# A change to a kernel

A Trainium2 kernel in Tile. Each change is traced through the code before it is run; then its result is given, and at the end why.

## The inputs

From the reference program:

~~~python
D_MODEL = 1024
BATCH = 1
SEQ = 512
DEPTH = 1
GRID_W = 64
CTX_LEN = 256
RET_HEADS = 4
RET_QK_DIM = 256
RET_V_DIM = 512
RET_CHUNK = 128
CONV_DIM = D_MODEL
CONV_WIDTH = 31
D_FF = 2816
ROPE_BASE = 10000.0
EPS = 1e-6
N_MOD = 9
RET_QK_W = RET_HEADS * RET_QK_DIM
RET_V_W = RET_HEADS * RET_V_DIM
K0 = RET_QK_W
V0 = 2 * RET_QK_W
G0 = V0 + RET_V_W
C0 = G0 + RET_V_W
GA0 = C0 + 2 * CONV_DIM
GB0 = GA0 + D_MODEL
IN_WIDTH = GB0 + D_MODEL
IN_SPLITS = (K0, V0, G0, C0, GA0, GB0)
kernel_name = 'hybrid_retention_conformer_dit'
F32 = jnp.float32
_first_inputs = setup_inputs
_narrow_inputs = setup_inputs
~~~

The reference program's inputs, by name, type and shape:

~~~text
x: float32 [1, 512, 1024]
c: float32 [1, 1024]
ctx: float32 [1, 256, 1024]
c_ctx: float32 [1024]
w_mod: float32 [1, 1024, 9216]
b_mod: float32 [1, 9216]
norm_ffn1: float32 [1, 1024]
w_ffn1_in: float32 [1, 1024, 5632]
w_ffn1_out: float32 [1, 2816, 1024]
norm_mix: float32 [1, 1024]
w_in: float32 [1, 1024, 10240]
ret_decay_f: float32 [1, 4]
ret_decay_b: float32 [1, 4]
ret_gn_w: float32 [1, 2048]
w_ret_out: float32 [1, 2048, 1024]
conv_w: float32 [1, 31, 1024]
conv_b: float32 [1, 1024]
conv_ln_w: float32 [1, 1024]
conv_ln_b: float32 [1, 1024]
w_conv_out: float32 [1, 1024, 1024]
w_out: float32 [1, 1024, 1024]
norm_ffn2: float32 [1, 1024]
w_ffn2_in: float32 [1, 1024, 5632]
w_ffn2_out: float32 [1, 2816, 1024]
final_norm: float32 [1024]
~~~

## The kernel

This version passes the check below.

~~~python
from contextlib import ExitStack
import numpy as np
import concourse.bass as bass
import concourse.tile as tile
from concourse import mybir
from concourse.masks import make_identity
from concourse._compat import with_exitstack
F32 = mybir.dt.float32
F32R = mybir.dt.float32r
BF16 = mybir.dt.bfloat16
AF = mybir.ActivationFunctionType
ALU = mybir.AluOpType
P = 128
D = 1024
KT = D // P
L = 512
LC = 256
DFF = 2816
NJ = DFF // P
GROUPS = ((0, 8), (8, 7), (15, 7))
GROUPS1 = ((0, 4), (4, 4), (8, 4), (12, 3), (15, 3), (18, 4))
STEPS_IN = (0, 2, 2, 6, 6, 8)
STEPS_OUT = (8, 6, 6, 6, 6, 0)
LA = L + LC
H = LA // 2
NH = 4
DV = 512
CW = 31
PAD = CW // 2
GRID_W = 64
EPS = 1e-6
ROPE_BASE = 10000.0
V_N1, V_NM, V_N2, V_FN, V_CB, V_LW, V_LB, V_GN, V_CW, V_BM = 0, 8, 16, 24, 32, 40, 48, 56, 72, 72 + 248
V_ALL = V_BM + 72
SX = 896
HALVES = (slice(0, 256), slice(256, 512))
SC = 640
CONV_AT = ((0, 1, 2), (3, 4), (5, 6), (7,))
MOD_STEPS = (
    [(2, b) for b in range(8)]
    + [(i, b) for b in range(8) for i in (3, 4)]
    + [(5, b) for b in range(8)]
    + [(i, b) for b in range(8) for i in (6, 7)]
    + [(8, b) for b in range(8)]
)
HOME = {"hx": "right1", "th": "left1", "tl": "left1", "wy": "left1", "sg": "left1", "wm": "left1"}
HOME.update({t: "left2" for t in ("gx", "gc", "y", "sx", "sc")})
HOME.update({t: "right2" for t in ("h", "o")})
@with_exitstack
def hybrid_layer_kernel(ctx: ExitStack, tc: tile.TileContext, a: dict, out: bass.AP):
    nc = tc.nc
    cp = ctx.enter_context(tc.tile_pool(name="cp", bufs=1))
    sp = ctx.enter_context(tc.tile_pool(name="sp", bufs=1))
    pp = ctx.enter_context(tc.tile_pool(name="pp", bufs=8, space=bass.MemoryType.PSUM))
    dp = ctx.enter_context(tc.tile_pool(name="dp", bufs=1, space=bass.MemoryType.DRAM))
    count = [0]
    pools = {}
    def open_pool(key, side):
        pools[key] = tc.alloc_tile_pool(name=key, bufs=1, side=side, reuse_waits="tile")
    def t_(shape, dt, tag, bufs=1):
        count[0] += 1
        pool = pools[HOME[tag.rstrip("0123456789")]] if tag.rstrip("0123456789") in HOME else sp
        return pool.tile(list(shape), dt, tag=tag, name=f"{tag}_{count[0]}", bufs=bufs)
    def tmp(shape=(P, 512), dt=F32):
        return t_(shape, dt, "t", 6)
    def ps(shape=(P, 512)):
        count[0] += 1
        return pp.tile(list(shape), F32, tag="ps", name=f"ps_{count[0]}")
    def f32(ap):
        return ap.bitcast(F32)
    def raw_tile(shape):
        return t_(shape, F32, "wraw", 4)
    def unit(src, n=1024):
        raw = raw_tile((P, n))
        nc.sync.dma_start(raw, src)
        hi = t_((P, n), F32R, "wh", 4)
        nc.scalar.copy(hi, raw)
        lo = t_((P, n), F32R, "wl", 4)
        nc.vector.tensor_sub(lo, raw, f32(hi))
        return hi, lo
    def units(src, n=1024):
        return [unit(src[:, i * n:(i + 1) * n], n) for i in range(2)]
    def mm3(o, w, x, first, last):
        nc.tensor.matmul(o, w[0], x[0], start=first, stop=False)
        nc.tensor.matmul(o, w[0], x[1], start=False, stop=False)
        nc.tensor.matmul(o, w[1], x[0], start=False, stop=last)
    def col(w, k, c=P):
        return w[0][:, k * c:(k + 1) * c], w[1][:, k * c:(k + 1) * c]
    def proj(o, w, xs, ks=None, c=slice(None)):
        n = len(xs)
        for k in range(n) if ks is None else ks:
            mm3(o, col(w, k), (xs[k][0][:, c], xs[k][1][:, c]), k == 0, k == n - 1)
    cs = cp.tile([P, KT, 2], F32, name="cs")
    nc.sync.dma_start(cs, a["ccT"])
    open_pool("right1", "right")
    open_pool("left1", "left")
    hx = [t_((P, LA), F32, f"hx{b}") for b in range(KT)]
    xs, cx = slice(0, L), slice(L, LA)
    vec = cp.tile([P, V_ALL], F32, name="vec")
    nc.gpsimd.dma_start(vec, a["vecs"])
    ccrow = [t_((P, D), F32, tag) for tag in ("kh", "kl")]
    crow = [raw_tile((P, D)) for _ in range(2)]
    for v in range(2):
        nc.vector.memset(crow[v], 0.0)
        nc.sync.dma_start(crow[v][0:1, :], a["cc"][:, v * D:(v + 1) * D])
    rope = cp.tile([P, 144], F32, name="rope")
    ident = cp.tile([P, P], F32, name="ident")
    make_identity(nc, ident)
    ident_h = cp.tile([P, P], F32, name="ident_h")
    nc.vector.tensor_scalar_mul(ident_h, ident, -0.5)
    ones = cp.tile([P, P], F32, name="ones")
    nc.vector.memset(ones, 1.0)
    epsb = cp.tile([P, 1], F32, name="epsb")
    nc.vector.memset(epsb, EPS)
    nc.scalar.activation(cs, cs, AF.Silu)
    first = tmp((P, P))
    nc.gpsimd.memset(first, 0.0)
    nc.gpsimd.memset(first[0:1, :], 1.0)
    ccps = []
    for v in range(2):
        nc.scalar.activation(crow[v][0:1, :], crow[v][0:1, :], AF.Silu)
        for i in range(2):
            pb, c = ps(), slice(512 * i, 512 * i + 512)
            nc.tensor.matmul(pb, first, crow[v][:, c], start=True, stop=True)
            ccps.append((ccrow[v][:, c], pb))
    mx = cp.tile([P, 72], F32, name="mx")
    mc = cp.tile([P, 40], F32, name="mc")
    dots = cp.tile([P, KT, 2, 2], F32, name="dots")
    rtags = [f"{t}{i}" for i in range(8) for t in ("th", "tl")]
    def first_mods(b):
        raw = [[t_((P, 512), F32, rtags[(4 * b + 2 * i + n) % 16]) for n in range(2)] for i in range(2)]
        for i in range(2):
            for n in range(2):
                nc.sync.dma_start(raw[i][n], a["w_mod0"][2 * b + i, :, n * 512:(n + 1) * 512])
        pm = ps()
        for k in range(KT):
            nc.tensor.matmul(pm[0:2, 0:P], cs[:, k, :], raw[0][k // 4][:, k % 4 * P:(k % 4 + 1) * P],
                             start=k == 0, stop=k == KT - 1)
        row = tmp()
        nc.vector.tensor_copy(row[0:2, 0:P], pm[0:2, 0:P])
        nc.tensor.transpose(pm[:, P:P + 2], row[0:2, 0:P], ident[0:2, 0:2])
        for n in range(2):
            c = slice(n * 512, (n + 1) * 512)
            nc.vector.scalar_tensor_tensor(tmp((P, 512), BF16), raw[1][n], 1.0, ccrow[0][:, c], ALU.mult, ALU.mult,
                                           accum_out=dots[:, b, 0, n:n + 1])
            m = tmp()
            nc.gpsimd.tensor_mul(m, raw[1][n], ccrow[1][:, c])
            nc.scalar.activation(m, m, AF.Copy, accum_out=dots[:, b, 1, n:n + 1])
        nc.vector.tensor_scalar(ab1[:, 0, b, :], pm[:, P:P + 2], bm1[:, 8 + b:9 + b], vec[:, V_N1 + b:V_N1 + b + 1],
                                ALU.add, ALU.mult)
        shift(slice(b, b + 1), 0)
    def shift(bs, v):
        t = ab1[:, 1, bs, v]
        nc.vector.tensor_add(t, dots[:, bs, v, 0], dots[:, bs, v, 1])
        nc.vector.tensor_add(t, t, vec[:, V_BM + bs.start:V_BM + bs.stop])
    def mods(n):
        i, b = MOD_STEPS[n]
        raw = t_((P, D), F32, "wm", 2)
        nc.gpsimd.dma_start(raw, a["w_mod"][n])
        j = 8 * i + b
        for v, dst in ((0, mx), (1, mc)):
            if v == 1 and i > 4:
                continue
            junk = tmp((P, D), BF16)
            nc.vector.scalar_tensor_tensor(
                junk, raw, 1.0, ccrow[v], ALU.mult, ALU.mult, accum_out=dst[:, j:j + 1])
    ab1 = cp.tile([P, 2, 8, 2], F32, name="ab1")
    deriv = {"x1": ab1[:, :, :, 0], "c1": ab1[:, :, :, 1]}
    def scale_shift(key, src, sc, sh, nrm, b, n=1):
        if key not in deriv:
            deriv[key] = cp.tile([P, 2, 8], F32, name=f"ab_{key}")
        t = deriv[key][:, :, b:b + n]
        j = 8 * sc + b
        nc.vector.tensor_add(t[:, 0, :], src[:, j:j + n], bm1[:, j:j + n])
        nc.vector.tensor_mul(t[:, 0, :], t[:, 0, :], vec[:, nrm + b:nrm + b + n])
        j = 8 * sh + b
        nc.vector.tensor_add(t[:, 1, :], src[:, j:j + n], vec[:, V_BM + j:V_BM + j + n])
    gnh = cp.tile([P, 16], F32, name="gnh")
    nc.vector.tensor_scalar_mul(gnh, vec[:, V_GN:V_GN + 16], -0.5)
    bm1 = cp.tile([P, 72], F32, name="bm1")
    nc.vector.tensor_scalar_add(bm1, vec[:, V_BM:V_BM + 72], 1.0)
    def gate_vec(key, src, i, half):
        t = cp.tile([P, 8], F32, name=f"g_{key}")
        nc.vector.tensor_add(t, src[:, 8 * i:8 * i + 8], vec[:, V_BM + 8 * i:V_BM + 8 * i + 8])
        if half:
            nc.vector.tensor_scalar_mul(t, t, 0.5)
        return t
    def square_sum(acc, src, b):
        if b == 0:
            nc.scalar.activation(acc, src, AF.Square)
            return None
        sq = tmp()[:, :src.shape[-1]]
        if b == KT - 1:
            nc.vector.tensor_mul(sq, src, src)
            return sq
        nc.scalar.activation(sq, src, AF.Square)
        nc.vector.tensor_add(acc, acc, sq)
    def rstd_sum(acc, sq, c):
        n = c.stop - c.start
        nt = n // P
        pv = ps()
        for i in range(nt):
            o = pv[:, 2 * i:2 * i + 2]
            nc.tensor.matmul(o, acc[:, c.start + i * P:c.start + (i + 1) * P], ones[:, 0:2], start=True, stop=False)
            nc.tensor.matmul(o, sq[:, i * P:(i + 1) * P], ones[:, 0:2], start=False, stop=True)
        v = tmp((P, 2, 4))
        y = v[:, 1, :nt]
        rsqrt(y, v[:, 0, :nt], pv[:, 0:2 * nt:2], 1.0 / D)
        dg = tmp()
        for i in range(nt):
            nc.vector.tensor_scalar_mul(dg[:, i * P:(i + 1) * P], ident_h, y[:, i:i + 1])
        return dg[:, :n]
    def rstd_bcast(dg):
        pr = ps()
        n = dg.shape[-1]
        nc.tensor.matmul(pr[:, :n], ones, dg, start=True, stop=True)
        return pr[:, :n]
    def preload_sqrt():
        nc.scalar.activation(tmp((P, 1)), epsb, AF.Sqrt)
    def rsqrt(y, var, src, scale):
        n = y.shape[-1]
        w = tmp((P, 8))
        root, w = w[:, 0:n], w[:, 4:4 + n]
        nc.scalar.activation(root, src, AF.Sqrt, scale=scale, bias=epsb)
        nc.vector.tensor_scalar(var, src, scale, EPS, ALU.mult, ALU.add)
        nc.vector.reciprocal(root, root)
        for i in range(n):
            c = slice(i, i + 1)
            nc.vector.scalar_tensor_tensor(w[:, c], root[:, c], var[:, c], root[:, c], ALU.mult, ALU.mult)
        nc.vector.scalar_tensor_tensor(y, w, -3.0, root, ALU.add, ALU.mult)
    def norm_mod(src, pr, t, b, hi, lo):
        v = tmp()[:, :src.shape[-1]]
        sh = t[:, 1, b:b + 1]
        nc.vector.scalar_tensor_tensor(v, src, t[:, 0, b:b + 1], pr, ALU.mult, ALU.mult)
        nc.scalar.activation(hi, v, AF.Identity, bias=sh)
        nc.vector.scalar_tensor_tensor(lo, v, sh, f32(hi), ALU.add, ALU.subtract)
    def norm_mods(src, pr, t, dst, c, blocks=range(KT)):
        for b in blocks:
            norm_mod(src[b][:, c], pr, t, b, dst[b][0][:, c], dst[b][1][:, c])
    def split(hi, lo, src):
        nc.scalar.copy(hi, src)
        nc.vector.tensor_sub(lo, src, f32(hi))
    def u_tiles():
        return [(t_((P, LA), F32R, f"uh{b}"), t_((P, LA), F32R, f"ul{b}")) for b in range(KT)]
    def part(us, c):
        return [(hi[:, c], lo[:, c]) for hi, lo in us]
    def ffn(w_in, w_out, u, tags, evac, head, tail):
        g = []
        def gated(j, pa, pb):
            s = tmp()
            nc.scalar.activation(s, pa, AF.Silu)
            nc.vector.tensor_mul(s, s, pb)
            hi, lo = t_((P, L), F32R, tags[2 * j]), t_((P, L), F32R, tags[2 * j + 1])
            split(hi, lo, s)
            g.append((hi, lo))
        for k0, nk in GROUPS:
            del g[:]
            j0 = 0
            if k0 == 0:
                for pw in head():
                    gated(j0, *pw)
                    j0 += 1
            for j in range(j0, nk):
                wa, wb = units(w_in[k0 + j])
                pa, pb = ps(), ps()
                proj(pa, wa, u)
                proj(pb, wb, u)
                gated(j, pa, pb)
            last = k0 + nk == NJ
            src = lambda mm: w_out[mm, :, 2 * k0 * P:2 * (k0 + nk) * P]
            for mm in range(2 if last else 4):
                w = units(src(mm), nk * P)
                for i in range(2):
                    px = ps()
                    proj(px, w[i], g)
                    evac(2 * mm + i, px, slice(0, L), last)
        w = units(src(2), nk * P) + units(src(3), nk * P)
        px = [ps() for _ in range(4)]
        for n, c in enumerate(HALVES):
            for i in range(4):
                proj(px[i][:, c], w[i], g, c=c)
                evac(4 + i, px[i][:, c], c, True)
                tail(4 * n + i)
    def weights(src, n=None):
        n = n or src.shape[-1]
        hi, lo = t_((P, n), F32R, "wh", 4), t_((P, n), F32R, "wl", 4)
        nc.scalar.copy(hi, src)
        nc.vector.tensor_sub(lo, src, f32(hi))
        return hi, lo
    def operands(kb):
        b1, b2 = hx[kb], hx[kb + 4]
        b11, b12, b21, b22 = b1[:, :H], b1[:, H:], b2[:, :H], b2[:, H:]
        ta, tb = t_((P, 2, H), F32, "sg", 4), t_((P, 2, H), F32, "sg", 4)
        nc.vector.tensor_sub(ta[:, 0, :], b11, b12)
        nc.vector.tensor_sub(ta[:, 1, :], b12, b22)
        nc.vector.tensor_sub(tb[:, 0, :], ta[:, 1, :], b11)
        nc.vector.tensor_add(tb[:, 1, :], b21, tb[:, 0, :])
        out = []
        for i, t in enumerate((ta, tb)):
            hi, lo = t_((P, 2, H), F32R, f"th{2 * kb + i}"), t_((P, 2, H), F32R, f"tl{2 * kb + i}")
            split(hi, lo, t)
            out += [(hi[:, n, :], lo[:, n, :]) for n in range(2)]
        return out
    def chunk(j, u, t, keep):
        r0, r1 = raw_tile((P, D)), raw_tile((P, D))
        nc.sync.dma_start(r0, a["w1i"][j, :, :D])
        nc.sync.dma_start(r1, a["w1i"][j, :, D:])
        q = D // 2
        a11, a12, a21, a22 = r0[:, :q], r0[:, q:], r1[:, :q], r1[:, q:]
        y = t_((P, q), F32, "wy")
        w0 = weights(r0)
        nc.vector.tensor_add(y, a21, a22)
        nc.vector.tensor_add(a21, a21, a11)
        w1 = weights(r1)
        w2 = weights(y)
        nc.vector.tensor_add(a11, y, a11)
        nc.vector.tensor_add(a12, a11, a12)
        w3 = weights(r0)
        lo_, hi_ = slice(0, H), slice(H, LA)
        pa, pb, pc, pd = (ps()[:, :H] for _ in range(4))
        def product(o, w, half, x, first):
            for k in range(4):
                ws = slice(half * q + k * P, half * q + (k + 1) * P)
                for n, (i, m) in enumerate(((0, 0), (0, 1), (1, 0))):
                    nc.tensor.matmul(o, w[i][:, ws], x[k][m], start=first and k == n == 0, stop=k == 3 and n == 2,
                                     skip_group_check=True)
        p1, p7 = tmp()[:, :H], tmp()[:, :H]
        s, c = t_((P, LA), F32, "sg", 4), t_((P, LA), F32, "sg", 4)
        product(pa, w0, 0, part(u[:4], lo_), True)
        nc.scalar.copy(p1, pa)
        product(pd, w1, 0, [x[1] for x in t], True)
        nc.scalar.copy(p7, pd)
        product(pa, w0, 1, part(u[4:], lo_), False)
        nc.scalar.activation(s[:, lo_], pa, AF.Silu)
        product(pd, w1, 1, [x[3] for x in t], False)
        product(pc, w2, 0, [x[0] for x in t], True)
        nc.vector.tensor_sub(p7, p7, pc)
        product(pb, w3, 0, [x[2] for x in t], True)
        nc.vector.tensor_add(p1, p1, pb)
        product(pc, w3, 1, part(u[4:], hi_), False)
        nc.vector.tensor_sub(c[:, lo_], pd, p1)
        nc.vector.tensor_sub(c[:, hi_], p7, p1)
        if not keep:
            nc.vector.tensor_add(s[:, hi_], p1, pc)
            nc.scalar.activation(s[:, hi_], s[:, hi_], AF.Silu)
            nc.vector.tensor_mul(s, s, c)
            return s
        nc.vector.tensor_mul(s[:, lo_], s[:, lo_], c[:, lo_])
        keep(s, lo_)
        nc.vector.tensor_add(s[:, hi_], p1, pc)
        nc.scalar.activation(s[:, hi_], s[:, hi_], AF.Silu)
        nc.vector.tensor_mul(s[:, hi_], s[:, hi_], c[:, hi_])
        keep(s, hi_)
    def ffn1(u):
        g = []
        def keep(j, s):
            hi, lo = t_((P, LA), F32R, f"hx{2 * j}"), t_((P, LA), F32R, f"hx{2 * j + 1}")
            split(hi, lo, s)
            g.append((hi, lo))
        def plain(pa, pb, pc):
            s = t_((P, LA), F32, "sg", 4)
            nc.scalar.activation(s[:, xs], pa, AF.Silu)
            nc.vector.tensor_mul(s[:, xs], s[:, xs], pb)
            nc.scalar.activation(s[:, cx], pc[:, 0, :], AF.Silu)
            nc.vector.tensor_mul(s[:, cx], s[:, cx], pc[:, 1, :])
            return s
        ux, uc = part(u, xs), part(u, cx)
        todo_g = [plain(*p) for p in start(ux, uc)]
        t = [operands(kb) for kb in range(4)]
        for j, s in enumerate(todo_g):
            keep(j, s)
        off = 0
        for gi, (k0, nk) in enumerate(GROUPS1):
            for j in range(2 if k0 == 0 else 0, nk):
                if k0 and j == nk - 1:
                    g.append((t_((P, LA), F32R, f"hx{2 * j}"), t_((P, LA), F32R, f"hx{2 * j + 1}")))
                    chunk(k0 + j, u, t, lambda s, c: split(g[-1][0][:, c], g[-1][1][:, c], s[:, c]))
                elif k0:
                    keep(j, chunk(k0 + j, u, t, None))
                if k0:
                    mod_step(STEPS_IN[gi] * (j + 1) // nk - STEPS_IN[gi] * j // nk)
                    continue
                wa, wb = units(a["w1i"][j])
                pa, pb, pc = ps(), ps(), ps((P, 2, LC))
                proj(pa, wa, ux)
                proj(pb, wb, ux)
                proj(pc[:, 0, :], wa, uc)
                proj(pc[:, 1, :], wb, uc)
                keep(j, plain(pa, pb, pc))
            n = 2 * nk * P
            last = k0 + nk == NJ
            gx_, gc_ = part(g, xs), part(g, cx)
            if last:
                h, hc = open_h()
            def out_units(mm):
                hi, lo = unit(a["w1o"][mm, :, off:off + n], n)
                return [(hi[:, i * n // 2:(i + 1) * n // 2], lo[:, i * n // 2:(i + 1) * n // 2]) for i in range(2)]
            for mm in () if last else range(4):
                mod_step(STEPS_OUT[gi] * (mm + 1) // 4 - STEPS_OUT[gi] * mm // 4)
                w = out_units(mm)
                px, pc = [ps() for _ in range(2)], [ps() for _ in range(2)]
                for ks in (range(nk - 1), (nk - 1,)) if mm == 0 else (range(nk),):
                    for i in range(2):
                        proj(px[i], w[i], gx_, ks)
                        proj(pc[i][:, :LC], w[i], gc_, ks)
                for i in range(2):
                    part_sum(2 * mm + i, px[i], pc[i][:, :LC])
            if last:
                w = [x for mm in range(4) for x in out_units(mm)]
                pc = [ps()[:, :LC] for _ in range(6)]
                for ks in (range(nk - 1), (nk - 1,)):
                    for i in range(6):
                        proj(pc[i], w[i], gc_, ks)
                        if ks[-1] == nk - 1:
                            evac1c(hc, i, pc[i])
                for i in (6, 7):
                    pc = ps()[:, :LC]
                    proj(pc, w[i], gc_)
                    evac1c(hc, i, pc)
                for i in range(4):
                    px = ps()
                    proj(px, w[i], gx_)
                    evac1(h, i, px, xs)
                    tail1(i - 4, h, hc)
                px = [ps() for _ in range(4)]
                for m, c in enumerate(HALVES):
                    for i in range(4):
                        proj(px[i][:, c], w[4 + i], gx_, c=c)
                        evac1(h, 4 + i, px[i][:, c], c)
                        tail1(4 * m + i, h, hc)
            off += n
            del g[:]
        return h
    whole, wholec = slice(0, L), slice(0, LC)
    def norm_start(b, c, pr, t, hi, lo):
        src = hx[b][:, c]
        v = tmp()[:, :src.shape[-1]]
        sh = t[:, 1, b:b + 1]
        nc.vector.scalar_tensor_tensor(v, src, t[:, 0, b:b + 1], pr, ALU.mult, ALU.mult)
        nc.scalar.activation(hi, v, AF.Identity, bias=sh)
        nc.vector.scalar_tensor_tensor(lo, v, sh, f32(hi), ALU.add, ALU.subtract)
        nc.scalar.activation(src, v, AF.Identity, bias=sh)
    def start(u, uc):
        for b in range(KT):
            nc.sync.dma_start(hx[b][:, xs], a["xT"][:, b, :])
        sq = [square_sum(acc, hx[b][:, xs], b) for b in range(KT)][-1]
        for o, pb in ccps:
            nc.scalar.copy(o, pb)
        w, px = [], [ps() for _ in range(4)]
        r1 = r1c = None
        done = [0, 0]
        def products(n, k1):
            for k in range(done[n], k1):
                for i in (2 * n, 2 * n + 1):
                    proj(px[i], w[i], u, (k,))
            done[n] = k1
        dg = rstd_sum(acc, sq, whole)
        for b in range(KT):
            first_mods(b)
            if b == 0:
                r1 = rstd_bcast(dg)
                w += units(a["w1i"][0])
            norm_start(b, xs, r1, deriv["x1"], *u[b])
            if b == 3:
                w += units(a["w1i"][1])
            if b == 5:
                for i in range(KT):
                    nc.sync.dma_start(hx[i][:, cx], a["ctxT"][:, i, :])
            if b >= 1:
                products(0, b - 1)
            if b >= 4:
                products(1, b - 2)
        sqc = [square_sum(accc, hx[j][:, cx], j) for j in range(KT)][-1]
        products(0, 7)
        dgc = rstd_sum(accc, sqc, wholec)
        products(1, 7)
        shift(slice(0, KT), 1)
        r1c = rstd_bcast(dgc)
        for b in range(KT):
            norm_start(b, cx, r1c, deriv["c1"], *uc[b])
        products(0, KT)
        products(1, KT)
        pc = [ps((P, 2, LC)) for _ in range(2)]
        for i in range(4):
            proj(pc[i // 2][:, i % 2, :], w[i], uc)
        nc.gpsimd.dma_start(rope, a["rope"])
        nc.gpsimd.dma_start(hdram[:, :, xs], a["xT"])
        nc.gpsimd.dma_start(hdram[:, :, cx], a["ctxT"])
        return [(px[0], px[1], pc[0]), (px[2], px[3], pc[1])]
    todo = list(range(len(MOD_STEPS)))
    hg = {key: cp.tile([P, 8], F32, name=f"g_{key}") for key in ("x1", "c1")}
    def mod_step(count):
        for _ in range(count):
            if todo:
                n = todo.pop(0)
                mods(n)
                if n < 8:
                    for key, src in (("x1", mx), ("c1", mc)):
                        nc.vector.tensor_scalar(hg[key][:, n:n + 1], src[:, 16 + n:17 + n],
                                                vec[:, V_BM + 16 + n:V_BM + 17 + n], 0.5, ALU.add, ALU.mult)
                if n == 23:
                    scale_shift("x2", mx, 4, 3, V_NM, 0, 8)
                    scale_shift("c2", mc, 4, 3, V_NM, 0, 8)
                if n == 31:
                    hg["x2"] = gate_vec("x2", mx, 5, False)
                if n == 47:
                    scale_shift("x3", mx, 7, 6, V_N2, 0, 8)
                if n == 55:
                    hg["x3"] = gate_vec("x3", mx, 8, True)
    def residual(dst, p, g, b):
        nc.vector.scalar_tensor_tensor(dst, p, g[:, b:b + 1], dst, ALU.mult, ALU.add)
    acc = t_((P, L), F32, "acc")
    accc = t_((P, LC), F32, "accc")
    hdram = dp.tile([P, KT, LA], F32, name="hdram")
    def part_sum(b, px, pc):
        r = t_((P, LA), F32, "sg", 4)
        nc.scalar.activation(r[:, xs], px, AF.Identity, scale=hg["x1"][:, b:b + 1])
        nc.scalar.activation(r[:, cx], pc, AF.Identity, scale=hg["c1"][:, b:b + 1])
        nc.gpsimd.dma_start(hdram[:, b, :], r, accum_op=ALU.add)
    def open_h():
        pools.pop("left1").release()
        open_pool("left2", "left")
        h = [t_((P, L), F32, f"gx{b}") for b in range(KT)]
        hc2 = [t_((P, 2, LC), F32, f"gc{i}") for i in range(4)]
        for i in range(4):
            nc.gpsimd.dma_start(hc2[i], hdram[:, 2 * i:2 * i + 2, cx])
        for b in range(KT):
            nc.gpsimd.dma_start(h[b], hdram[:, b, xs])
        return h, [hc2[b // 2][:, b % 2, :] for b in range(KT)]
    def evac1(h, b, p, c):
        residual(h[b][:, c], p, hg["x1"], b)
        st["sq", c.start] = square_sum(acc[:, c], h[b][:, c], b)
        nc.gpsimd.dma_start(hdram[:, b, c], h[b][:, c])
    def evac1c(hc, b, p):
        residual(hc[b], p, hg["c1"], b)
        st["sqc"] = square_sum(accc, hc[b], b)
    st = {}
    def tail1(n, h, hc):
        if n == -4:
            preload_sqrt()
            st["c"] = rstd_sum(accc, st["sqc"], wholec)
        if n == -3:
            st["rc"] = rstd_bcast(st["c"])
            u = u_tiles()
            st["u"], st["uc"] = part(u, xs), part(u, cx)
        if -3 <= n <= 0:
            norm_mods(hc, st["rc"], deriv["c2"], st["uc"], wholec, range(2 * n + 6, 2 * n + 8))
        if n == 4:
            st["a"] = rstd_sum(acc, st["sq", 0], HALVES[0])
        if n == 6:
            st["ra"] = rstd_bcast(st["a"])
        if n == 7:
            norm_mods(h, st["ra"], deriv["x2"], st["u"], HALVES[0], range(4))
    h = ffn1(u_tiles())
    pools.pop("right1").release()
    open_pool("right2", "right")
    lg = cp.tile([P, 8], F32, name="lg")
    s_ = cp.tile([P, 4, 8], F32, name="lg_s")
    dec = t_((P, 8), F32, "kl")
    nc.gpsimd.dma_start(dec, a["dec"].broadcast_to([P, 8]))
    az, e, sr, s2 = (s_[:, i, :] for i in range(4))
    nc.scalar.activation(az, dec, AF.Abs)
    nc.scalar.activation(e, az, AF.Exp, scale=-1.0)
    nc.vector.tensor_scalar_add(az, e, 2.0)
    nc.vector.reciprocal(az, az)
    nc.vector.tensor_mul(sr, e, az)
    nc.vector.tensor_mul(s2, sr, sr)
    nc.vector.tensor_scalar_mul(e, s2, 1.0 / 15)
    for k in (13, 11, 9, 7, 5, 3):
        nc.vector.scalar_tensor_tensor(e, e, 1.0 / k, s2, ALU.add, ALU.mult)
    nc.vector.scalar_tensor_tensor(e, e, 1.0, sr, ALU.add, ALU.mult)
    nc.vector.tensor_scalar_min(az, dec, 0.0)
    nc.vector.scalar_tensor_tensor(lg, e, -2.0, az, ALU.mult, ALU.add)
    uc, u = st["uc"], st["u"]
    def head2(n):
        if n == 0:
            st["b"] = rstd_sum(acc, st["sq", 256], HALVES[1])
            norm_mods(h, st["ra"], deriv["x2"], u, HALVES[0], range(4, KT))
        if n == 2:
            norm_mods(h, rstd_bcast(st["b"]), deriv["x2"], u, HALVES[1])
    ypart = dp.tile([P, KT, NH, L], F32, name="ypart")
    conv = []
    def conv_chunk(j):
        wa, wg = units(a["w_cv"][j])
        pa, pg = ps(), ps()
        proj(pg, wg, u)
        proj(pa, wa, u)
        y = t_((P, L + 2 * PAD), F32, "y", 2)
        nc.gpsimd.memset(y[:, 0:PAD], 0.0)
        nc.gpsimd.memset(y[:, PAD + L:], 0.0)
        s = tmp()
        nc.scalar.activation(s, pg, AF.Sigmoid)
        nc.vector.tensor_mul(y[:, PAD:PAD + L], s, pa)
        o = t_((P, L), F32, f"h{j}")
        p0 = tc.cur_priority
        tc.cur_priority = p0 + 500
        w0 = V_CW + j * CW
        nc.vector.tensor_scalar(
            o, y[:, 0:L], vec[:, w0:w0 + 1], vec[:, V_CB + j:V_CB + j + 1], ALU.mult, ALU.add)
        for t in range(1, CW):
            nc.vector.scalar_tensor_tensor(
                o, y[:, t:t + L], vec[:, w0 + t:w0 + t + 1], o, ALU.mult, ALU.add)
        tc.cur_priority = p0
        conv.append(o)
    def roped(p, half, hi, lo):
        if half == 0:
            cs, sn = rope[:, 0:8], rope[:, 8:16]
            br = lambda x, q: x[q].unsqueeze(2).broadcast_to([x[q].shape[0], 8, GRID_W])
        else:
            cs, sn = rope[:, 16:80], rope[:, 80:144]
            br = lambda x, q: x[q].unsqueeze(1).broadcast_to([x[q].shape[0], 8, GRID_W])
        v3 = lambda x, q: x[q].rearrange("p (r w) -> p r w", w=GRID_W)
        t1, t2 = tmp(), tmp()
        al, lw, up = slice(0, P), slice(0, 64), slice(64, P)
        nc.vector.tensor_mul(v3(t1, al), v3(p, al), br(cs, al))
        nc.vector.tensor_mul(v3(t2, lw), v3(p, up), br(sn, up))
        nc.vector.tensor_mul(v3(t2, up), v3(p, lw), br(sn, lw))
        nc.vector.tensor_add(t1, t1, t2)
        split(hi, lo, t1)
    def windows(strip, off, n):
        w = strip[:, off:off + n]
        return bass.AP(w.tensor, w.offset, [list(w.ap[0]), [P, 2], [1, n]])
    def strips(hd):
        gf, gb = lg[:, hd:hd + 1], lg[:, 4 + hd:5 + hd]
        sx = t_((P, SX), F32, "sx")
        sc = t_((P, SC), F32, "sc")
        for strip, name, n, op in ((sx, "dist_x", SX, nc.vector.tensor_mul), (sc, "dist_c", SC, nc.vector.tensor_add)):
            d0, d1 = raw_tile((P, n)), raw_tile((P, n))
            nc.sync.dma_start(d0, a[name][:, 0, :])
            nc.sync.dma_start(d1, a[name][:, 1, :])
            nc.scalar.activation(strip, d0, AF.Exp, scale=gf)
            nc.scalar.activation(d1, d1, AF.Exp, scale=gb)
            op(strip, strip, d1)
        return sx, sc
    todo_conv = [list(c) for c in CONV_AT]
    def conv_at(hd):
        if todo_conv[hd]:
            conv_chunk(todo_conv[hd].pop(0))
    def retention(hd):
        kch = t_((P, 2, LC), F32R, "gc6")
        kcl = t_((P, 2, LC), F32R, "gc7")
        kh = t_((P, 2, L), F32R, "kh")
        kl = t_((P, 2, L), F32R, "kl")
        q = []
        def keys_c(wk):
            pc = ps((P, 2, LC))
            for i in range(2):
                proj(pc[:, i, :], wk[i], uc)
                if hd == 0:
                    head2(i)
            nc.scalar.activation(kch, pc, AF.Copy, scale=0.25)
            nc.vector.scalar_tensor_tensor(kcl, pc, 0.25, f32(kch), ALU.mult, ALU.subtract)
        def rotated(w, halves, hook=None):
            px = [ps() for _ in w]
            for c in halves:
                for i in range(len(w)):
                    proj(px[i][:, c], w[i], u, c=c)
                if hook:
                    hook()
                    hook = None
            return px
        def keys(px):
            for i in range(2):
                roped(px[i], i, kh[:, i, :], kl[:, i, :])
        def queries(px):
            for i in range(2):
                hi, lo = t_((P, L), F32R, f"gx{12 + 2 * i}"), t_((P, L), F32R, f"gx{13 + 2 * i}")
                roped(px[i], i, hi, lo)
                q.append((hi, lo))
        if hd == 0:
            w = units(a["w_k"][hd])
            keys_c(w)
            w += units(a["w_q"][hd])
            px = rotated(w, HALVES, lambda: head2(2))
            keys(px[:2])
            queries(px[2:])
            sx, sc = strips(hd)
            conv_at(hd)
        else:
            queries(rotated(units(a["w_q"][hd]), (whole,)))
            wk = units(a["w_k"][hd])
            keys(rotated(wk, (whole,)))
            sx, sc = strips(hd)
            keys_c(wk)
        v = []
        def values():
            pv = [ps() for _ in range(6)]
            for half in range(2):
                wv = units(a["w_v"][hd, half])
                for i in range(2):
                    for tb in range(6):
                        for kk in range(2):
                            k = 4 * half + 2 * i + kk
                            src, o = (u[k], tb * P) if tb < 4 else (uc[k], (tb - 4) * P)
                            mm3(pv[tb], (src[0][:, o:o + P], src[1][:, o:o + P]),
                                col(wv[i], kk, DV), k == 0, k == KT - 1)
            for tb in range(6):
                hi, lo = t_((P, DV), F32R, f"gx{2 * tb}"), t_((P, DV), F32R, f"gx{2 * tb + 1}")
                split(hi, lo, pv[tb])
                v.append((hi, lo))
        on, gate = [], []
        def gates(i, w):
            pg = ps()
            proj(pg, w, u)
            g = t_((P, 2, L), F32, "kh" if i < 2 else "kl") if i % 2 == 0 else gate[-1][0]
            nc.scalar.activation(g[:, i % 2, :], pg, AF.Silu)
            gate.append((g, g[:, i % 2, :]))
        for nh in range(2):
            qs = slice(nh * 256, (nh + 1) * 256)
            pt = []
            for i in range(3):
                pq = ps((P, 2, 256))
                for jj in range(2):
                    mb = 2 * i + 1 - jj
                    for kb in range(2):
                        if mb < 4:
                            ks = slice(mb * P, (mb + 1) * P)
                            w = kh[:, kb, ks], kl[:, kb, ks]
                        else:
                            ks = slice((mb - 4) * P, (mb - 3) * P)
                            w = kch[:, kb, ks], kcl[:, kb, ks]
                        mm3(pq[:, jj, :], w, (q[kb][0][:, qs], q[kb][1][:, qs]), kb == 0, kb == 1)
                s = tmp((P, 2, 256))
                if i < 2:
                    dw = windows(sx, 384 - P * (2 * i + 1) + nh * 256, 256)
                else:
                    dw = windows(sc, nh * 256, 256)
                nc.vector.tensor_mul(s, pq, dw)
                hi, lo = t_((P, 2, 256), F32R, f"gc{i}"), t_((P, 2, 256), F32R, f"gc{3 + i}")
                split(hi, lo, s)
                pt.append((hi, lo))
            if nh == 0:
                values()
                conv_at(hd)
            else:
                wr = units(a["w_rg"][2 * hd])
                for i in range(2):
                    gates(i, wr[i])
            for nb in range(2):
                tb = 2 * nh + nb
                po = ps()
                for mb in range(6):
                    hi, lo = pt[mb // 2]
                    w = (hi[:, 1 - mb % 2, nb * P:(nb + 1) * P], lo[:, 1 - mb % 2, nb * P:(nb + 1) * P])
                    mm3(po, w, v[mb], mb == 0, mb == 5)
                bs = tmp((P, 16))
                nc.vector.bn_stats(bs[:, 0:6], po)
                nc.vector.bn_aggr(bs[:, 6:8], bs[:, 0:6])
                rsqrt(bs[:, 9:10], bs[:, 8:9], bs[:, 7:8], 1.0)
                o = t_((P, DV), F32, f"o{tb}")
                nc.vector.tensor_scalar(o, po, bs[:, 6:7], bs[:, 9:10], ALU.subtract, ALU.mult)
                on.append(o)
        r = []
        def gated(db):
            pt = ps()
            for tb in range(4):
                nc.tensor.transpose(pt[:, tb * P:(tb + 1) * P], on[tb][:, db * P:(db + 1) * P], ident)
            gn = 4 * hd + db
            s = gate[db][1]
            nc.vector.scalar_tensor_tensor(s, pt, gnh[:, gn:gn + 1], s, ALU.mult, ALU.mult)
            hi, lo = t_((P, L), F32R, f"gx{2 * db}"), t_((P, L), F32R, f"gx{2 * db + 1}")
            split(hi, lo, s)
            r.append((hi, lo))
        wr = units(a["w_rg"][2 * hd + 1])
        for i in range(2):
            gates(2 + i, wr[i])
        for db in range(4):
            gated(db)
        conv_at(hd)
        for half in range(2):
            w = units(a["w_ro"][hd, half])
            py = [ps() for _ in range(4)]
            for k in range(4):
                for n in range(4):
                    ws = slice(k * 256 + (n % 2) * P, k * 256 + (n % 2 + 1) * P)
                    mm3(py[n], (w[n // 2][0][:, ws], w[n // 2][1][:, ws]), r[k], k == 0, k == 3)
            for n in range(4):
                yo = tmp()
                nc.scalar.copy(yo, py[n])
                nc.gpsimd.dma_start(ypart[:, 4 * half + n, hd, :], yo)
    for hd in range(NH):
        retention(hd)
    ret, gcv, z = [], [], []
    ztags = [f"gx{i}" for i in range(8, 16)] + [f"gc{i}" for i in range(8)]
    def layer_norm(m):
        if m == 0:
            acc = t_((P, L), F32, "acc")
            nc.vector.tensor_add(acc, conv[0], conv[1])
            for j in range(2, KT):
                nc.vector.tensor_add(acc, acc, conv[j])
            nc.vector.tensor_scalar_mul(acc, acc, 1.0 / D)
            st["acc"] = acc
        if m == 1:
            pm = ps()
            nc.tensor.matmul(pm, ones, st["acc"], start=True, stop=True)
            for j in range(KT):
                nc.vector.tensor_sub(conv[j], conv[j], pm)
            acc = st["acc"] = t_((P, L), F32, "acc")
            st["sq"] = [square_sum(acc, conv[j], j) for j in range(KT)][-1]
        if m == 3:
            st["dg"] = rstd_sum(st["acc"], st["sq"], whole)
        if m == 4:
            st["rl"] = rstd_bcast(st["dg"])
        for j in range(2 * (m - 4), 2 * (m - 3)) if m >= 4 else ():
            nc.vector.tensor_mul(conv[j], conv[j], st["rl"])
            s = tmp()
            nc.scalar.activation(s, conv[j], AF.Silu, scale=vec[:, V_LW + j:V_LW + j + 1], bias=vec[:, V_LB + j:V_LB + j + 1])
            hi, lo = t_((P, L), F32R, ztags[2 * j]), t_((P, L), F32R, ztags[2 * j + 1])
            split(hi, lo, s)
            z.append((hi, lo))
    for m in range(KT):
        wa, wb = units(a["w_gab"][m])
        pa, pb = ps(), ps()
        proj(pa, wa, u)
        proj(pb, wb, u)
        yp = [raw_tile((P, 2, L)) for _ in range(2)]
        for i in range(2):
            nc.gpsimd.dma_start(yp[i], ypart[:, m, 2 * i:2 * i + 2, :])
        s = tmp()
        nc.scalar.activation(s, pa, AF.Sigmoid)
        if m < 4:
            g = t_((P, L), F32, f"o{m}")
        else:
            if m % 2 == 0:
                g2 = t_((P, 2, L), F32, "kh" if m == 4 else "kl")
            g = g2[:, m % 2, :]
        nc.scalar.activation(g, pb, AF.Sigmoid)
        gcv.append(g)
        nc.vector.tensor_add(yp[0], yp[0], yp[1])
        nc.vector.tensor_add(yp[0][:, 0, :], yp[0][:, 0, :], yp[0][:, 1, :])
        o = t_((P, L), F32, f"gx{m}")
        nc.vector.tensor_mul(o, yp[0][:, 0, :], s)
        ret.append(o)
        layer_norm(m)
    mg = part(u_tiles(), xs)
    for mm in range(4):
        w = units(a["w_co"][mm])
        for i in range(2):
            m = 2 * mm + i
            pc = ps()
            proj(pc, w[i], z)
            s = tmp()
            nc.vector.tensor_mul(s, gcv[m], pc)
            nc.vector.tensor_add(s, s, ret[m])
            split(*mg[m], s)
    h = [t_((P, L), F32, f"h{b}") for b in range(KT)]
    for b in range(KT):
        nc.gpsimd.dma_start(h[b], hdram[:, b, xs])
    acc = t_((P, L), F32, "acc")
    def evac_o(m, p, c):
        residual(h[m][:, c], p, hg["x2"], m)
        st["sq", c.start] = square_sum(acc[:, c], h[m][:, c], m)
    for mm in range(2):
        w = units(a["w_o"][mm])
        for i in range(2):
            po = ps()
            proj(po, w[i], mg)
            evac_o(2 * mm + i, po, whole)
    w = units(a["w_o"][2]) + units(a["w_o"][3])
    preload_sqrt()
    po = [ps() for _ in range(4)]
    u = [(t_((P, L), F32R, f"gx{2 * b}"), t_((P, L), F32R, f"gx{2 * b + 1}")) for b in range(KT)]
    for n, c in enumerate(HALVES):
        for i in range(4):
            proj(po[i][:, c], w[i], mg, c=c)
            evac_o(4 + i, po[i][:, c], c)
            if (n, i) == (1, 0):
                st["a"] = rstd_sum(acc, st["sq", 0], HALVES[0])
            if (n, i) == (1, 2):
                norm_mods(h, rstd_bcast(st["a"]), deriv["x3"], u, HALVES[0])
    acc3 = acc
    acc = t_((P, L), F32, "accc")
    def head3():
        ws = units(a["w2i"][0]) + units(a["w2i"][1])
        px = [ps() for _ in range(4)]
        for n, c in enumerate(HALVES):
            for i in range(4):
                proj(px[i][:, c], ws[i], u, c=c)
                if (n, i) == (0, 0):
                    dg = rstd_sum(acc3, st["sq", 256], HALVES[1])
                if (n, i) == (0, 2):
                    norm_mods(h, rstd_bcast(dg), deriv["x3"], u, HALVES[1])
        return [(px[0], px[1]), (px[2], px[3])]
    def evac2(b, p, c, last):
        residual(h[b][:, c], p, hg["x3"], b)
        if last:
            st["sf", c.start] = square_sum(acc[:, c], h[b][:, c], b)
    def finish(n, pr):
        c = HALVES[n]
        for b in range(KT):
            if b % 2 == 0:
                o = tmp((P, 2, 256))
            nc.vector.scalar_tensor_tensor(
                o[:, b % 2, :], h[b][:, c], vec[:, V_FN + b:V_FN + b + 1], pr, ALU.mult, ALU.mult)
            if b % 2 == 1:
                (nc.sync, nc.scalar)[b // 2 % 2].dma_start(out[n, :, b - 1:b + 1, :], o)
    def tail3(n):
        if n == 0:
            preload_sqrt()
        if n == 4:
            st["fa"] = rstd_sum(acc, st["sf", 0], HALVES[0])
        if n == 5:
            finish(0, rstd_bcast(st["fa"]))
    ffn(a["w2i"], a["w2o"], u, [f"{t}{i}" for t in ("gc", "uh") for i in range(8)], evac2, head3, tail3)
    finish(1, rstd_bcast(rstd_sum(acc, st["sf", 256], HALVES[1])))
    for key in ("left2", "right2"):
        pools.pop(key).release()
def _constants():
    half = P
    inv = (np.float32(ROPE_BASE) ** (-np.arange(0, half, 2, dtype=np.float32) / np.float32(half))).astype(np.float32)
    rows = np.arange(8, dtype=np.float32)
    cols = np.arange(GRID_W, dtype=np.float32)
    parts = []
    for pos in (rows, cols):
        ang = (inv[:, None] * pos[None, :]).astype(np.float32).astype(np.float64)
        c, s = np.cos(ang) * 0.25, np.sin(ang) * 0.25
        parts += [np.concatenate([c, c]), np.concatenate([s, -s])]
    rope = np.concatenate(parts, axis=1).astype(np.float32)
    p = np.arange(P)[:, None]
    d = np.arange(SX)[None, :] - 384 - p
    dist_x = np.stack([np.maximum(d, 0), np.maximum(-d, 0)], axis=1).astype(np.float32)
    j = np.arange(SC)[None, :]
    dist_c = np.stack([np.maximum(j + 128 - p, 0), np.maximum(640 - j + p, 0)], axis=1).astype(np.float32)
    return rope, dist_x, dist_c
def _layout(x, c, ctx, c_ctx, w_mod, b_mod, norm_ffn1, w_ffn1_in, w_ffn1_out, norm_mix, w_in, ret_decay_f,
            ret_decay_b, ret_gn_w, w_ret_out, conv_w, conv_b, conv_ln_w, conv_ln_b, w_conv_out, w_out, norm_ffn2,
            w_ffn2_in, w_ffn2_out, final_norm):
    def chans(v):
        return v.reshape(-1, P).T
    def square(w):
        k, n = w.shape
        return w.reshape(k // P, P, n // 256, 2, P).transpose(2, 1, 3, 0, 4).reshape(n // 256, P, -1)
    def halves(w):
        k, n = w.shape
        return w.reshape(k // P, P, 2, n // 256, P).transpose(3, 1, 2, 0, 4).reshape(n // 256, P, -1)
    def out_groups(w, groups):
        return np.concatenate([square(w[k0 * P:(k0 + nk) * P]) for k0, nk in groups], axis=2)
    wm = w_mod[0].T.reshape(9, 8, P, D)
    wn = w_mod[0][:, D:2 * D].reshape(KT, P, 8, P).transpose(2, 1, 0, 3).reshape(8, P, -1)
    wi = w_in[0]
    q0, k0, v0, g0, c0, ga0 = 0, 1024, 2048, 4096, 6144, 8192
    wv = wi[:, v0:g0].reshape(2, 4, P, NH, DV).transpose(3, 0, 2, 1, 4).reshape(NH, 2, P, -1)
    wro = w_ret_out[0].reshape(NH, 4, P, 2, 2, 256).transpose(0, 3, 2, 4, 1, 5).reshape(NH, 2, P, -1)
    vecs = [chans(v) for v in (norm_ffn1[0], norm_mix[0], norm_ffn2[0], final_norm, conv_b[0], conv_ln_w[0],
                               conv_ln_b[0], ret_gn_w[0])]
    vecs.append(conv_w[0].reshape(CW, KT, P).transpose(2, 1, 0).reshape(P, -1))
    vecs.append(chans(b_mod[0]))
    rope, dist_x, dist_c = _constants()
    return {
        "xT": x[0].T.reshape(KT, P, L).transpose(1, 0, 2),
        "ctxT": ctx[0].T.reshape(KT, P, LC).transpose(1, 0, 2),
        "ccT": np.stack([c[0].reshape(KT, P).T, c_ctx.reshape(KT, P).T], axis=2),
        "cc": np.concatenate([c[0], c_ctx])[None, :],
        "dec": np.concatenate([ret_decay_f[0], ret_decay_b[0]])[None, :],
        "vecs": np.concatenate(vecs, axis=1),
        "w_mod0": np.stack([w for b in range(8) for w in (wn[b], wm[0, b])]),
        "w_mod": np.stack([wm[i, b] for i, b in MOD_STEPS]),
        "w1i": halves(w_ffn1_in[0]),
        "w1o": out_groups(w_ffn1_out[0], GROUPS1),
        "w_q": square(wi[:, q0:k0]),
        "w_k": square(wi[:, k0:v0]),
        "w_v": wv,
        "w_rg": square(wi[:, g0:c0]),
        "w_cv": halves(wi[:, c0:ga0]),
        "w_gab": halves(wi[:, ga0:]),
        "w_ro": wro,
        "w_co": square(w_conv_out[0]),
        "w_o": square(w_out[0]),
        "w2i": halves(w_ffn2_in[0]),
        "w2o": out_groups(w_ffn2_out[0], GROUPS),
        "rope": rope,
        "dist_x": dist_x,
        "dist_c": dist_c,
    }
def kernel(**inputs):
    import concourse.bacc as _bacc
    from concourse.bass_utils import run_bass_kernel_spmd as _run
    laid = _layout(**{k: np.asarray(v) for k, v in inputs.items()})
    nc = _bacc.Bacc("TRN2", target_bir_lowering=False, num_devices=1, dynamic_dma_scratch_size=4096)
    arrays, args = {}, {}
    for name, v in laid.items():
        v = np.ascontiguousarray(v)
        arrays[f"in_{name}"] = v
        args[name] = nc.dram_tensor(f"in_{name}", v.shape, mybir.dt.from_np(v.dtype), kind="ExternalInput").ap()
    out = nc.dram_tensor("out_dram", (2, P, KT, L // 2), F32, kind="ExternalOutput").ap()
    with tile.TileContext(nc) as tc:
        hybrid_layer_kernel(tc, args, out)
    r = _run(nc, [arrays], core_ids=[0])
    o = r.results[0]["out_dram"]
    return np.ascontiguousarray(o.transpose(0, 3, 2, 1).reshape(1, L, D))
~~~

## The check

Each version is built for the chip and then run in the instruction-level simulator with its race detector on. The run must end, and the outputs must be finite and agree with the reference within bounds. A version can fail by a data race, a semaphore race, a deadlock, NaN or inf, wrong values, a read of memory that it has not written, or a refusal by the build. The simulator fills memory that was never written with NaN and refuses most reads of bytes that still belong to an earlier tile. Tile gives a tile its slot at its first write; tiles of one tag take their slots in the order in which the code first writes them, while other ready work may be reordered; a deadlock over slots is found when the kernel is built.

## Change 1, to the kernel above

~~~diff
--- before.py
+++ after.py
@@ -301,7 +301,7 @@
             split(hi, lo, t)
             out += [(hi[:, n, :], lo[:, n, :]) for n in range(2)]
         return out
-    def chunk(j, u, t, keep):
+    def chunk(j, u, t, beside, keep):
         r0, r1 = raw_tile((P, D)), raw_tile((P, D))
         nc.sync.dma_start(r0, a["w1i"][j, :, :D])
         nc.sync.dma_start(r1, a["w1i"][j, :, D:])
@@ -332,6 +332,7 @@
         nc.scalar.copy(p7, pd)
         product(pa, w0, 1, part(u[4:], lo_), False)
         nc.scalar.activation(s[:, lo_], pa, AF.Silu)
+        beside()
         product(pd, w1, 1, [x[3] for x in t], False)
         product(pc, w2, 0, [x[0] for x in t], True)
         nc.vector.tensor_sub(p7, p7, pc)
@@ -371,14 +372,16 @@
             keep(j, s)
         off = 0
         for gi, (k0, nk) in enumerate(GROUPS1):
+            steps = spread(STEPS_IN[gi], 2 * nk - 1)
+            beside = lambda: mod_step(next(steps))
             for j in range(2 if k0 == 0 else 0, nk):
                 if k0 and j == nk - 1:
                     g.append((t_((P, LA), F32R, f"hx{2 * j}"), t_((P, LA), F32R, f"hx{2 * j + 1}")))
-                    chunk(k0 + j, u, t, lambda s, c: split(g[-1][0][:, c], g[-1][1][:, c], s[:, c]))
+                    chunk(k0 + j, u, t, beside, lambda s, c: split(g[-1][0][:, c], g[-1][1][:, c], s[:, c]))
                 elif k0:
-                    keep(j, chunk(k0 + j, u, t, None))
+                    keep(j, chunk(k0 + j, u, t, beside, None))
+                    beside()
                 if k0:
-                    mod_step(STEPS_IN[gi] * (j + 1) // nk - STEPS_IN[gi] * j // nk)
                     continue
                 wa, wb = units(a["w1i"][j])
                 pa, pb, pc = ps(), ps(), ps((P, 2, LC))
@@ -395,8 +398,8 @@
             def out_units(mm):
                 hi, lo = unit(a["w1o"][mm, :, off:off + n], n)
                 return [(hi[:, i * n // 2:(i + 1) * n // 2], lo[:, i * n // 2:(i + 1) * n // 2]) for i in range(2)]
+            steps = spread(STEPS_OUT[gi], 8)
             for mm in () if last else range(4):
-                mod_step(STEPS_OUT[gi] * (mm + 1) // 4 - STEPS_OUT[gi] * mm // 4)
                 w = out_units(mm)
                 px, pc = [ps() for _ in range(2)], [ps() for _ in range(2)]
                 for ks in (range(nk - 1), (nk - 1,)) if mm == 0 else (range(nk),):
@@ -404,6 +407,7 @@
                         proj(px[i], w[i], gx_, ks)
                         proj(pc[i][:, :LC], w[i], gc_, ks)
                 for i in range(2):
+                    beside()
                     part_sum(2 * mm + i, px[i], pc[i][:, :LC])
             if last:
                 w = [x for mm in range(4) for x in out_units(mm)]
@@ -489,6 +493,8 @@
         return [(px[0], px[1], pc[0]), (px[2], px[3], pc[1])]
     todo = list(range(len(MOD_STEPS)))
     hg = {key: cp.tile([P, 8], F32, name=f"g_{key}") for key in ("x1", "c1")}
+    def spread(total, slots):
+        return (total * (i + 1) // slots - total * i // slots for i in range(slots))
     def mod_step(count):
         for _ in range(count):
             if todo:
@@ -547,10 +553,6 @@
             norm_mods(hc, st["rc"], deriv["c2"], st["uc"], wholec, range(2 * n + 6, 2 * n + 8))
         if n == 4:
             st["a"] = rstd_sum(acc, st["sq", 0], HALVES[0])
-        if n == 6:
-            st["ra"] = rstd_bcast(st["a"])
-        if n == 7:
-            norm_mods(h, st["ra"], deriv["x2"], st["u"], HALVES[0], range(4))
     h = ffn1(u_tiles())
     pools.pop("right1").release()
     open_pool("right2", "right")
@@ -574,8 +576,10 @@
     uc, u = st["uc"], st["u"]
     def head2(n):
         if n == 0:
+            ra = rstd_bcast(st["a"])
+            norm_mods(h, ra, deriv["x2"], u, HALVES[0], range(4))
             st["b"] = rstd_sum(acc, st["sq", 256], HALVES[1])
-            norm_mods(h, st["ra"], deriv["x2"], u, HALVES[0], range(4, KT))
+            norm_mods(h, ra, deriv["x2"], u, HALVES[0], range(4, KT))
         if n == 2:
             norm_mods(h, rstd_bcast(st["b"]), deriv["x2"], u, HALVES[1])
     ypart = dp.tile([P, KT, NH, L], F32, name="ypart")
@@ -645,9 +649,10 @@
         def keys_c(wk):
             pc = ps((P, 2, LC))
             for i in range(2):
-                proj(pc[:, i, :], wk[i], uc)
-                if hd == 0:
-                    head2(i)
+                for ks in (range(4), range(4, KT)):
+                    proj(pc[:, i, :], wk[i], uc, ks)
+                    if hd == i == ks[0] == 0:
+                        head2(0)
             nc.scalar.activation(kch, pc, AF.Copy, scale=0.25)
             nc.vector.scalar_tensor_tensor(kcl, pc, 0.25, f32(kch), ALU.mult, ALU.subtract)
         def rotated(w, halves, hook=None):
@@ -655,9 +660,9 @@
             for c in halves:
                 for i in range(len(w)):
                     proj(px[i][:, c], w[i], u, c=c)
-                if hook:
-                    hook()
-                    hook = None
+                    if hook:
+                        hook()
+                        hook = None
             return px
         def keys(px):
             for i in range(2):
@@ -674,8 +679,8 @@
             px = rotated(w, HALVES, lambda: head2(2))
             keys(px[:2])
             queries(px[2:])
+            conv_at(hd)
             sx, sc = strips(hd)
-            conv_at(hd)
         else:
             queries(rotated(units(a["w_q"][hd]), (whole,)))
             wk = units(a["w_k"][hd])
~~~

### Trace

1. Hunks in order.
 - `chunk` takes `beside` and calls it after the first Silu: a mod step now runs while `pa..pd` (PSUM tag `ps`) and `p1`, `p7` (tag `t`) are live.
 - `ffn1` makes `steps = spread(STEPS_IN[gi], 2 * nk - 1)` and a lambda `beside`; the old `mod_step` after each chunk is gone.
 - The out loop uses `spread(STEPS_OUT[gi], 8)` and calls `beside()` before each `part_sum`.
 - `spread` is a generator of step counts.
 - `tail1` loses n == 6 and n == 7; `head2(0)` now does the `ra` broadcast and norms 0..3 for half 0 of `u`.
 - `keys_c` splits `proj` into k 0..3 and 4..7, with `head2(0)` between them for hd 0, i 0.
 - `rotated` runs its hook after the first product instead of after the first half.
 - `conv_at(hd)` comes before `strips(hd)` for hd 0.

2. Names. `spread` is defined below `ffn1` but before the call `h = ffn1(u_tiles())`, so it exists when called. The lambda reads `steps` late, so after the rebinding to the `STEPS_OUT` generator the same `beside` draws from that one. Both chunk calls pass five arguments in the new order. `st["ra"]` has no remaining reader, since `head2` uses local `ra`.

3. Can `next(steps)` run dry or leave steps over? In a group with nk = 4, three chunks call it once inside and once after, and the last only inside: 3·2 + 1 = 7 = 2·4 − 1. With nk = 3: 5. Group 0 makes no chunk calls, and its total is 0. The out loop makes 4·2 = 8 calls. Sums: 0+2+2+6+6+8 = 24 and 8+6+6+6+6+0 = 32, giving 56, the length of `MOD_STEPS` (8+16+8+16+8). Counts match exactly.

4. Does `part_sum(b)` read a gate column before it is written? In group 0 `spread(8, 8)` yields 1 each. First trip: `beside()` does n = 0 and writes `hg["x1"][:, 0:1]` and `hg["c1"][:, 0:1]`, then `part_sum(0)` reads column 0. Middle trip: mm = 1, i = 1, n = 3, `part_sum(3)` reads column 3. Last: n = 7, `part_sum(7)`. Writer precedes reader on each trip, with no spare trip between them. Columns come from `mx[:, 16 + n]` and `mc[:, 16 + n]`, both written in `mods(n)` as i = 2.

5. Do later derived vectors arrive in time, and does `wm` outlive its pool? Group 5 has total 8 in 7 slots: counts 1,1,1,1,1,1,2. The final two, n = 54 and 55, run inside the last chunk. That is before `open_h`, which releases `left1`, the home of `wm`. `deriv["c2"]`, `deriv["x2"]` (n = 23) and `hg["x2"]` (n = 31) are also complete by then, and `kl` is reused by `dec` only afterwards. Closed.

6. Could mods inside `chunk` deadlock on tag `t`? Six slots of 2048 bytes; a junk of 1024 bf16 is 2048 bytes as well. `p1` and `p7` are first written by the scalar copies before `beside()` and hold two. Four remain, and each junk depends only on `wm` data and `ccrow`, never on later chunk work, so it frees itself. Two mods in the last call have i = 8, one junk each. `mods` takes no `ps` tile, so the four banks held by the chunk have no new competitor. For its slot, the `wm` load waits for readers of the load two earlier, which are the vector products. On Pool, the accumulate store of `part_sum(b)` waits for a ScalarE result that needs gate b, whose `wm` load is traced before that store. No cycle.

7. Are the new neighbours on VectorE ordered? The mod products come between the write of `p7` and `tensor_sub(p7, p7, pc)`; they touch junk, `raw`, `ccrow` and `mx`/`mc` only. The gate update reads an accumulator output of the same engine; the Trainium skill's VectorE page warns that such a read needs a wait, and these are tile accesses that the framework tracks. The access pair itself is unaltered.

8. `st["a"]` now lives from `tail1(4)` to `head2(0)`. Is its tmp slot safe? After it come square tiles for b = 5, 6, released after their adds, and b = 7, held as `st["sq", 256]`. The `lg` code takes no tmp. On entry to `head2(0)` two of six slots are held. The broadcast frees the first; norms 0..3 rotate one `v` each; `rstd_sum` for b needs `w`, `v`, `dg` beside the held square, four in all. Fits.

9. Is `u` half 0 complete before use? `keys_c` reads only `uc` and weights. `head2(0)` writes blocks 0..3 and then 4..7 for columns 0..255; the first `u` reader is `rotated`, later. `h` tiles `gx0..7` stay until `values` reuses those tags, after `head2(2)`. Writers all precede.

10. PSUM in `keys_c`. `pc` is (P, 2, 256) fp32, one 2 KiB bank. For i = 0, k = 0 carries `start`; k = 4..7 carry none, with `stop` at 7. In the gap `head2(0)` runs matmuls into `pr` and `pv`, other tiles and so other banks. The PSUM page of the Trainium skill says a start clears bits only in its own bank and written quadrants, so the open sum keeps its bits. Then i = 1 starts in `pc` after i = 0 has finished; data of i = 0 is not cleared. The condition `hd == i == ks[0] == 0` is true once, for `range(4)`. Banks live: `pc`, `ra`, `pv`, at most three.

11. `rotated` with the hook earlier: `px[0][:, 0:256]` is done, then `head2(2)` broadcasts `st["b"]`, created in `head2(0)`, and writes `u` columns 256..511. Products i = 1..3 of half 0 read columns 0..255, disjoint. Half 1 follows the norm. Four `px`, one `pr` and a possibly unevacuated `pc` make six of eight banks. `px[0]` half 1 gets its own start only after half 0's sum is finished. The hook is cleared after one call.

12. Conv before strips at hd 0. `conv_chunk(0)` takes two `wraw`, `wh`, `wl` slots; the four earlier weight pairs are released by the finished `rotated`, which needs neither conv nor strips. Strips then take `wraw` in pairs, consumed by Exp and one vector op. Outside `strips`, `sx`, `sc` are first read in the score loop, after both calls. The delayed taps hold `y` slot one of two and `h0`, as before. No slot is awaited by its own holder.

13. Forecast: no fault found. The riskiest access is `part_sum(b)` reading gate column b with a margin of zero steps; it is closed by `spread(8, 8)` giving one step per call with `beside()` just above `part_sum`. The open sum in `pc` across `head2(0)` comes second, closed by separate banks. A pass is expected.

Verdict before the run: it passes the check (chance of passing: 93 in 100).

### Result

The version passed the check. It also gave the right result on a Trainium2 chip.

## Why change 1 passed

A near version read memory that it had not written, or went out of bounds:

~~~text
RuntimeError: Attempt to read data for sbuf tensor g_x1_126 (id: 32) accessed memory that's uninitialized
~~~

From that version to this one:

~~~diff
--- before.py
+++ after.py
@@ -408,6 +408,6 @@
                         proj(pc[i][:, :LC], w[i], gc_, ks)
                 for i in range(2):
+                    beside()
                     part_sum(2 * mm + i, px[i], pc[i][:, :LC])
-                    beside()
             if last:
                 w = [x for mm in range(4) for x in out_units(mm)]
~~~

The tight spot is group 0 of `GROUPS1`. `part_sum(b, ...)` scales by `hg["x1"][:, b:b + 1]` and `hg["c1"][:, b:b + 1]`, and the only writer of column b is `mod_step` at n = b. `STEPS_IN[0]` is 0, so no column is ready when the output loop starts. `spread(STEPS_OUT[gi], 8)` with total 8 gives one step per call. With `beside()` above `part_sum`, n = 0 is written before column 0 is read, and likewise up to n = 7 before column 7.

The near version differs only in having `beside()` below `part_sum`. Its `part_sum(0)` then reads column 0 of `hg["x1"]` with no write traced before it, so Tile has no earlier writer to order it after. The message names `g_x1_126`, which fits the tile named `g_x1` in `hg`; it does not print the reading instruction, so `nc.scalar.activation(r[:, xs], px, AF.Identity, scale=...)` is the likely one. Every later column would be read one step early too. The deciding rule, that unwritten bytes may as a rule not be read, comes from the check and the message.

The kernel before the change was protected by `mod_step` at the head of each `mm` trip, two steps ahead of two `part_sum` calls. The near version on a chip: not run.

The trace in hindsight. The forecast was right. Step 4 decided it: it ran n = 0, 3 and 7 against `part_sum` and found the writer one call ahead with no spare trip, exactly what the near version's message tests. Step 3 supports it: 7 calls for nk = 4, 5 for nk = 3, and 24 + 32 = 56 steps, all recounted. The pass also settles the doubts closed in steps 6, 8, 10, 11 and 12: slots of tag `t`, the later use of `st["a"]`, the open sum in `pc`, the earlier hook and the conv order, in the simulator and in the chip run.

To carry over. When work that fills a table one column per call is spread among its consumers, run the first trip by hand: check that the call writing column b is traced before the consumer of column b, and count what earlier groups have already written.
